# A change to a kernel

A Trainium2 kernel in raw Bass. Each change is traced through the code before it is run; then its result is given, and at the end why.

## The inputs

From the reference program:

~~~python
D_MODEL = 1024
BATCH = 1
SEQ = 512
DEPTH = 2
HEAD_DIM = 64
ROT_DIM = HEAD_DIM // 4
ROPE_THETA = 500000.0
NORM_EPS = 1e-6
Q_BLOCK = 128
D_FF = 2816
SB_HEADS = 4
NSA_HEADS = 8
NSA_GROUPS = 2
NSA_HPG = NSA_HEADS // NSA_GROUPS
NSA_CMP_LEN = 32
NSA_CMP_STRIDE = 16
NSA_CMP_HIDDEN = 2 * HEAD_DIM
NSA_SEL_LEN = 64
NSA_SEL_N = 16
NSA_WINDOW = 512
NSA_FORCED_SCORE = 1.0e4
DSA_HEADS = 4
DSA_IDX_HEADS = 8
DSA_IDX_DIM = 32
DSA_IDX_ROT = DSA_IDX_DIM // 4
DSA_TOPK = 256
SB_W = SB_HEADS * HEAD_DIM
NSA_QW = NSA_HEADS * HEAD_DIM
NSA_KVW = NSA_GROUPS * HEAD_DIM
DSA_QW = DSA_HEADS * HEAD_DIM
IN_WIDTHS = (SB_W, SB_W, SB_W,
             NSA_QW, NSA_KVW, NSA_KVW, NSA_KVW, NSA_KVW, NSA_KVW, NSA_KVW, 3 * NSA_HEADS,
             DSA_QW, HEAD_DIM, HEAD_DIM, DSA_IDX_HEADS * DSA_IDX_DIM, DSA_IDX_DIM, DSA_IDX_HEADS)
D_IN = sum(IN_WIDTHS)
DEPTH_2 = 1
HEADS_PER_GROUP = 8
DILATED_GROUPS = ((128, 1), (512, 4), (2048, 16))
N_GROUPS = len(DILATED_GROUPS)
def setup_inputs(seed=0):
    out = dict(first_inputs(seed))
    for name, value in second_inputs(seed + 1).items():
        if name != "x":
            out[name + "_2"] = value
    return out
def setup_inputs(seed=0):
    import zlib
    import numpy as np
    out = dict(_drawn_inputs(seed))
    spreads = {}
    factors = {'ffn1_norm': 2.922,
     'nsa_q_norm': 8.0,
     'nsa_k_norm': 8.0,
     'dsa_q_norm': 8.0,
     'dsa_k_norm': 8.0,
     'ffn2_norm': 4.012,
     'b_glu_2': 24.033,
     'b_conv_ln_2': 24.805,
     'rel_bias_table_2': 8.0,
     'g_pre_mix_2': 8.0,
     'b_dw_2': 31.689,
     'g_conv_ln_2': 8.0,
     'b_conv_out_2': 37.349,
     'g_post_mix_2': 8.0,
     'g_pre_ffn_2': 7.27,
     'g_post_ffn_2': 8.0}
    for name, (base, spread) in spreads.items():
        noise = np.random.default_rng([zlib.crc32(name.encode()), seed]).standard_normal(out[name].shape)
        drawn = base * np.exp(spread * noise) if base else spread * noise
        out[name] = jnp.asarray(drawn.astype(out[name].dtype))
    for name, factor in factors.items():
        out[name] = (out[name] * factor).astype(out[name].dtype)
    return out
~~~

## The kernel

This version passes the check below. Parts that the changes do not touch are left out, as marked.

~~~python
import math
import itertools
from contextlib import ExitStack
import numpy as np
import concourse.bass as bass
from concourse import mybir
P = 128
F32 = mybir.dt.float32
F32R = mybir.dt.float32r
ALU = mybir.AluOpType
ACT = mybir.ActivationFunctionType
AX = mybir.AxisListType
D, S, L = 1024, 512, 2
KD = D // P
# ... lines 15 to 20 left out
UNIT = 8 * P
SLOTS = 4
AHEAD = 3
GATE_UNITS, GATE_SLOTS = 16, 2
FFN_UNITS = 2 * FT + KD * 3
HD, G, SB_H = 64, 2, 4
STRIDE, NC = 16, 32
IDX_D = 32
# ... lines 29 to 31 left out
NG, NH2, CW = 3, 8, 31
CU = S + CW - 1
BW = 640
B2_WIDTHS = dict(b_value=KD, b_gate=KD, b_dw=KD, w_dw=KD * CW, g_ln=KD, b_ln=KD, b_conv_out=KD, g_post_mix=KD, g_post_ffn=KD)
B2 = {n: (sum(list(B2_WIDTHS.values())[:i]), w) for i, (n, w) in enumerate(B2_WIDTHS.items())}
B2_COLS = sum(B2_WIDTHS.values())
SBUF_END = 229344
class Place:
    def __init__(self, nc, start):
        self.nc, self.at, self.most = nc, start, start
    def tensor(self, name, cols, dtype=F32):
        t = self.nc.alloc_sbuf_tensor_at(name, [P, cols], dtype, offset=self.at)
        self.at += -(-cols * 4 // 32) * 32
        assert self.at <= 229368, (name, self.at)
        return t
def program(nc, A, out, layers=L, dumps=()):
    n_units = A["units"].shape[0]
    fixed = Place(nc, 16512)
# ... lines 50 to 52 left out
    h_hi = fixed.tensor("h_hi", KD * S, F32R)
    h_lo = fixed.tensor("h_lo", KD * S, F32R)
    raw = [fixed.tensor(f"unit_raw{s}", UNIT) for s in range(SLOTS)]
    w_hi, w_lo = [], []
    for i in range(SLOTS):
        if i == GATE_SLOTS:
            w_idle_at = fixed.at
        w_hi.append(fixed.tensor(f"unit_hi{i}", UNIT, F32R))
        w_lo.append(fixed.tensor(f"unit_lo{i}", UNIT, F32R))
    cst = fixed.tensor("constants", A["constants"].shape[1])
    gains = fixed.tensor("gains", A["gains"].shape[1])
# ... lines 64 to 69 stand in the diff
    ident, ones = cst[:, 0:P], cst[:, P:2 * P]
    inv_d_sq = cst[:, 2 * P:3 * P]
    inv_d = inv_d_sq[:, 0:1]
    arena = fixed.at
# ... lines 74 to 82 left out
    o_hi = part3.tensor("o_hi", KD * S, F32R)
    o_lo = part3.tensor("o_lo", KD * S, F32R)
    m_hi = part3.tensor("m_hi", KD * S, F32R)
    m_lo = part3.tensor("m_lo", KD * S, F32R)
# ... lines 87 to 119 left out
    cmp_t, gate_z = idle.tensor("cmp_t", 256), idle.tensor("gate_z", S)
# ... lines 121 to 146 left out
    b2 = nc.alloc_sbuf_tensor_at("block2_columns", [P, B2_COLS], F32, offset=SBUF_END - B2_COLS * 4)
# ... lines 148 to 152 left out
    u_conv = blk.tensor("u_conv", KD * CU)
    merge = Place(nc, blk.at)
    m_lo2 = merge.tensor("m_lo2", KD * S, F32R)
    ya = nc.alloc_sbuf_tensor_at("ya", [P, KD * S], F32, offset=merge.at)
    m_hi2 = merge.tensor("m_hi2", KD * S, F32R)
    c_hi_at = merge.at
# ... lines 159 to 165 stand in the diff
    o_hi2 = split_o.tensor("o_hi2", 4 * S, F32R)
    v2 = blk.tensor("v2", TB * NG * 512)
    qk = [blk.tensor(f"qk{i}", 6 * S) for i in range(2)]
# ... lines 169 to 173 left out
    y_mix = nc.alloc_sbuf_tensor_at("y_mix", [P, KD * S], F32, offset=c_hi_at)
    x_kept = nc.dram_tensor("x_kept", (P, KD * S), F32, kind="Internal").ap()
    gates_kept = nc.dram_tensor("gates_kept", (GATE_UNITS, P, S), F32, kind="Internal").ap()
    bias_once = nc.dram_tensor("bias_once", (NG * NH2, BW), F32, kind="Internal").ap()
    bias_dram = nc.dram_tensor("bias_rows", (NG * NH2, P * BW), F32, kind="Internal").ap()
    def bc(name, i):
        return b2[:, B2[name][0] + i:B2[name][0] + i + 1]
    def tile(t, k, n=S):
        return t[:, k * n:(k + 1) * n]
    bank = [nc.alloc_psum_tensor(f"bank{i}", [P, S], F32) for i in range(8)]
# ... lines 184 to 188 left out
    unit_hi, unit_lo, unit_used = sem("unit_hi_done"), sem("unit_lo_done"), sem("unit_used")
    arrived, released = sem("arrived"), sem("released")
    passed = sem("passed")
    gate_sent = sem("gate_sent")
    stored, x_final, x_final_pool = sem("stored"), sem("x_final"), sem("x_final_pool")
    bias_made, bias_stored = sem("bias_made"), sem("bias_stored")
    bias_in = [sem(f"bias_in{i}") for i in range(2)]
    s = {}
    for n in ("gains_in bias_tab_in bias_mm bias_out_a bias_out_v glu qk_out o_out conv job_parts mean centred c_norm c_val c_hi c_lo ya_out x_post y_norm "
              "sq_summed stat_sum stat_std stat_rs stat_diag rstd h_f32 h_hi h_lo "
              "dve_step x_val x_hi x_lo pad sb_out v_out t_out turned roped small_out hid cmp_mm cmp_keys cmp_turned mixer_in zn head_sum head_std gates vcb_zero x_sent x_back gate_z ab_scaled sig_in0 sig_in1 "
              "job_red job_sc job_exp job_tr job_pv pt_out ring_in ring_out o_part gate up sig_ab rs_out hid_n hid_tr split_hi split_lo coef cmp_scaled sb_z sb_sp sb_c sb_w sb_o sb_d sb_zm sb_abs sb_e sb_ln idx_acc "
              "cmp_exp cmp_sub merged_o o_hi o_lo o_tr sig branches part_sum m_val m_hi m_lo "
              "silu prod act_hi act_lo x_new sq zeroed ssq_add").split():
        s[n] = sem(n)
# ... lines 204 to 206 left out
    def fence(e, f):
        e.drain().then_inc(arrived, 1)
        if e is nc.gpsimd:
            e.wait_ge(arrived, 4 * f + 4)
            e.sem_inc(passed, 1)
# ... lines 212 to 214 left out
        e.sem_inc(passed, 1)
    def split_hi(act, r, u):
        act.wait_ge(raw_full[u % SLOTS], 16 * (r + u // SLOTS + 1))
        if not isinstance(r, int) or r * SLOTS + u >= SLOTS:
            act.wait_ge(unit_used, SLOTS * r + u - (SLOTS - 1) + 1)
        nc.scalar.activation(w_hi[u % SLOTS][:], raw[u % SLOTS][:], ACT.Copy).then_inc(unit_hi, 1)
    def split_lo(dve, r, u):
        dve.wait_ge(unit_hi, SLOTS * r + u + 1)
        nc.vector.tensor_tensor(w_lo[u % SLOTS][:], raw[u % SLOTS][:], w_hi[u % SLOTS][:].bitcast(F32),
                                ALU.subtract).then_inc(unit_lo, 1)
    def three(out_ap, w_h, w_l, r_h, r_l, first, last):
        nc.tensor.matmul(out_ap, w_h, r_h, start=first, stop=False)
        nc.tensor.matmul(out_ap, w_h, r_l, start=False, stop=False)
        return nc.tensor.matmul(out_ap, w_l, r_h, start=False, stop=last)
    def unit_product(pe, r, u, dst, hi, lo, k0=0, n=8, first=True, last=True, late=None, each=None):
        pe.wait_ge(unit_lo, SLOTS * r + u + 1)
        for k in range(n):
            w = slice(k * P, (k + 1) * P)
            if late is not None and k == n - 1:
                pe.wait_ge(late, n)
            if each is not None:
                pe.wait_ge(each, k + 1)
            mm = three(dst, w_hi[u % SLOTS][:, w], w_lo[u % SLOTS][:, w], tile(hi, k0 + k), tile(lo, k0 + k),
                       first and k == 0, last and k == n - 1)
        mm.then_inc(unit_used, 1)
    SPREAD_AT = 5
    def unit_part(pe, r, u, dst, first, end):
        if first == 0:
            pe.wait_ge(unit_lo, SLOTS * r + u + 1)
        for k in range(first, end):
            w = slice(k * P, (k + 1) * P)
            mm = three(dst[:], w_hi[u % SLOTS][:, w], w_lo[u % SLOTS][:, w], tile(h_hi, k), tile(h_lo, k), k == 0, k == KD - 1)
        if end == KD:
            mm.then_inc(unit_used, 1)
# ... lines 249 to 255 left out
    def sum_pe(pe):
        pe.wait_ge(consts_loaded, 16)
        for b in range(TB):
            mm = nc.tensor.matmul(bank[7][:, b:b + 1], ssq[:, b * P:(b + 1) * P], inv_d, start=True, stop=True)
        mm.then_inc(s["stat_sum"], 1)
# ... lines 261 to 272 left out
    def stats_act(act, use, eps, sums=None):
        act.wait_ge(s["stat_sum"], use + 1)
        nc.scalar.activation(tiny[:, 0:TB], bank[7][:, 0:TB] if sums is None else sums[:, 0:TB], ACT.Sqrt, bias=eps).then_inc(s["stat_std"], 1)
    def stats_dve(dve, use):
        dve.wait_ge(s["stat_std"], use + 1)
        nc.vector.reciprocal(tiny[:, 4:4 + TB], tiny[:, 0:TB]).then_inc(s["stat_rs"], 1)
        dve.wait_ge(s["stat_rs"], use + 1)
        for b in range(TB):
            nc.vector.tensor_scalar(diag[:, b * P:(b + 1) * P], ident, tiny[:, 4 + b:5 + b], None,
                                    ALU.mult).then_inc(s["stat_diag"], 1)
        dve.wait_ge(s["rstd"], use + 1)
    def scaled_hi(act, xk, hk, gain):
        nc.scalar.activation(hk, xk, ACT.Copy, scale=gain).then_inc(s["h_hi"], 1)
# ... lines 286 to 289 left out
    def ffn_pe(pe, f, r, post=False):
# ... lines 291 to 336 left out
    def ffn_act(act, f, r, g=None, last=False):
# ... lines 338 to 363 left out
    def ffn_dve(dve, f, r, g=None, last=False):
# ... lines 365 to 369 left out
        dve.sem_inc(s["x_new"], 2)
# ... lines 371 to 416 left out
    def sum_squares(pool, use=0):
# ... lines 418 to 420 left out
            nc.gpsimd.tensor_tensor(ssq[:], ssq[:], sq[m % 2][:], ALU.add).then_inc(s["ssq_add"], 1)
# ... lines 422 to 424 left out
    def natural_unit(pe, r, u, banks, k0, nk, cols, first, last, read=None):
# ... lines 426 to 603 left out
    def mix1_dve(dve, f, r):
# ... lines 605 to 643 left out
        for u in range(32):
# ... lines 645 to 667 left out
            for c in range(3):
                for pair, at in enumerate((14, 15)):
# ... lines 670 to 675 left out
                    for b in blocks:
                        last = normalise(4 * c + b, zn[b], every, n, gn[:, c * 512:c * 512 + n * HD],
                                         cos16[:, b * 16:(b + 1) * 16], sin16[:, b * 16:(b + 1) * 16])
                        if c == 2:
                            link(last)
                            last = rope(zn[b][:, 128:512], every, 12, IDX_D, 4, cos8[:, b * 8:(b + 1) * 8], sin8[:, b * 8:(b + 1) * 8])
# ... lines 682 to 732 left out
        b, at = divmod(q, JOBS)
        uses = [("turn", *tile_of(q))] if tile_of(q) else []
# ... lines 735 to 757 left out
    gate_pieces, gate_end, at = {}, {0: -1}, 24 + GATE_FIRST
# ... lines 759 to 790 left out
    def mix2_pe(pe, f, r):
# ... lines 792 to 807 left out
        def turn(n, kb):
            pe.wait_ge(s["job_exp"], 4 * n + 4)
            dst = ring(("turn", n, kb))
            for c in range(4):
                mm = nc.tensor.transpose(dst[:, c * P:(c + 1) * P], prob[n % 2][:, c * S + kb * P:c * S + (kb + 1) * P], ident)
            mm.then_inc(s["ring_in"], 1)
# ... lines 814 to 840 left out
        def index(b, h):
            n, rows = (b + 1) * P, slice(32 * (h % 4), 32 * (h % 4) + 32)
            nc.tensor.matmul(ring(("index", b, h))[:, 0:n], heads_t[rows, (9 + h // 4) * S + b * P:(9 + h // 4) * S + (b + 1) * P],
                             heads_t[rows, 11 * S:11 * S + n], start=True, stop=True).then_inc(s["ring_in"], 1)
# ... lines 845 to 955 left out
            nc.scalar.activation(qk_hi_tile(t), tile(heads_t, t), ACT.Copy).then_inc(s["split_hi"], 1)
# ... lines 957 to 971 left out
                src = arrives(("turn", *tile_of(q)))
# ... lines 973 to 1099 left out
                dve.sem_inc(s["o_out"], 1)
# ... lines 1101 to 1122 left out
            nc.vector.tensor_tensor(tile(qk_lo, t), tile(heads_t, t), qk_hi_tile(t).bitcast(F32), ALU.subtract).then_inc(s["split_lo"], 1)
        dve.wait_ge(s["split_hi"], 10)
        nc.vector.tensor_tensor(kc_lo[:], kc_t[:], kc_hi[:].bitcast(F32), ALU.subtract).then_inc(s["split_lo"], 1)
# ... lines 1126 to 1181 left out
    def mix3_act(act, f, r, gn_col, l):
        def gates_in(m):
            if m == 0:
                act.wait_ge(gate_sent, 16 * GATE_UNITS * l + 16 * GATE_UNITS)
            act.dma_start(sig_ab[m % 2][:].rearrange("p (e t) -> p e t", e=2),
                          gates_kept[2 * m:2 * m + 2].rearrange("e p t -> p e t")).then_inc(s[f"sig_in{m % 2}"], 16)
        fence(act, f)
        for t in range(KD):
            nc.scalar.activation(tile(o_hi, t), tile(o_t, t), ACT.Copy).then_inc(s["o_hi"], 1)
# ... lines 1191 to 1208 left out
            nc.scalar.activation(tile(m_hi, m), val[0][:], ACT.Copy).then_inc(s["m_hi"], 1)
# ... lines 1210 to 1229 left out
        dve.sem_inc(s["x_new"], 2)
# ... lines 1231 to 1233 left out
            nc.vector.tensor_tensor(tile(o_lo, t), tile(o_t, t), tile(o_hi, t).bitcast(F32), ALU.subtract).then_inc(s["o_lo"], 1)
# ... lines 1235 to 1250 left out
            nc.vector.tensor_tensor(sig_c[m % 3][:], sig_c[m % 3][:], branch_bank(m, 2)[:], ALU.mult).then_inc(s["branches"], 1)
# ... lines 1252 to 1254 left out
            nc.vector.tensor_tensor(val[0][:], part[0][:], sig_c[m % 3][:], ALU.add).then_inc(s["m_val"], 1)
            dve.wait_ge(s["m_hi"], m + 1)
            nc.vector.tensor_tensor(tile(m_lo, m), val[0][:], tile(m_hi, m).bitcast(F32), ALU.subtract).then_inc(s["m_lo"], 1)
# ... lines 1258 to 1266 left out
                nc.vector.tensor_tensor(x[:, a], x[:, a], bank[3 + t % 2][:], ALU.add).then_inc(s["x_new"], 1)
# ... lines 1268 to 1272 left out
    def bias_rows_pe(pe):
        pe.wait_ge(s["bias_tab_in"], 32)
        for g in range(NG):
# ... lines 1276 to 1278 left out
            nc.tensor.matmul(bank[2 * g + 1][0:NH2, 0:P], lhs, hot[:, 512:BW], start=True, stop=True).then_inc(s["bias_mm"], 1)
    def bias_loads_act(act):
        act.dma_start(bias_tab[0:33, :], A["bias_table"]).then_inc(s["bias_tab_in"], 16)
        act.dma_start(one_hot[0:33, :], A["bias_one_hot"]).then_inc(s["bias_tab_in"], 16)
    def bias_rows_act(act):
        for g in range(NG):
            act.wait_ge(s["bias_mm"], g + 1)
            row = bias_row[0:NH2, g * BW:(g + 1) * BW]
            nc.scalar.activation(row[:, 0:512], bank[2 * g][0:NH2, :], ACT.Copy)
            nc.scalar.activation(row[:, 512:BW], bank[2 * g + 1][0:NH2, 0:P], ACT.Copy).then_inc(s["bias_out_a"], 1)
    def bias_rows_pool(pool):
        for g in range(NG):
            pool.wait_ge(s["bias_out_a"], g + 1)
            pool.dma_start(bias_once[g * NH2:(g + 1) * NH2], bias_row[0:NH2, g * BW:(g + 1) * BW]).then_inc(bias_made, 16)
    def bias_copies_pool(pool, l):
        n = NG * NH2 // L
        pool.wait_ge(bias_made, 16 * NG)
        rows = bias_once[bass.ds(n * l, n)].unsqueeze(1).to_broadcast([n, P, BW])
# ... lines 1297 to 1302 stand in the diff
    def job2(n):
        return n // 8, n // 4, n % 4
    def qk_tile(p, h, i):
        return slice(64 * (h % 2), 64 * (h % 2) + 64), qk[p % 2], i * S
    def blk1_pe(pe, f, r):
        pe.wait_ge(s["h_lo"], 2)
# ... lines 1309 to 1368 left out
        def slot(p, t):
            if 0 <= t - 2 < 8:
                pv(8 * p + t - 2)
            if t < 8:
                sc(8 * p + t)
            if 0 <= t - 1 < 8:
                tr(8 * p + t - 1)
        for p in range(PAIRS):
            for i in range(6):
                u = 28 + 6 * p + i
                pe.wait_ge(s["v_out"], 3 * TB)
                if 6 * p + i >= 2:
                    pe.wait_ge(s["qk_out"], 6 * p + i - 1)
                pe.wait_ge(unit_lo, SLOTS * r + u + 1)
                for k in range(KD):
                    w = slice(k * P, (k + 1) * P)
                    mm = three(bank[i % 2][:], w_hi[u % SLOTS][:, w], w_lo[u % SLOTS][:, w], tile(h_hi, k), tile(h_lo, k),
                               k == 0, k == KD - 1)
                    if k == 3 and p > 0:
                        slot(p - 1, 2 * i)
# ... lines 1389 to 1396 stand in the diff
        stats_act(act, 0, eps_col[:, 0:1])
        for u in range(12):
            split_hi(act, r, u + AHEAD)
            if u >= 8:
                act.wait_ge(unit_used, SLOTS * r + u + 1 + 1)
                for k in (2 * u - 16, 2 * u - 15):
                    act.wait_ge(s["h_f32"], k + 1)
                    nc.scalar.activation(tile(h_hi, k), val[k % 2][:], ACT.Copy).then_inc(s["h_hi"], 1)
            if u % 4 == 3:
                g = u // 4
                act.wait_ge(s["stat_rs"], 1)
                act.wait_ge(unit_used, SLOTS * r + u + 1 + 1)
# ... lines 1409 to 1412 left out
        for u in range(12, 28):
            c, j = divmod(u - 12, 2)
            split_hi(act, r, u + AHEAD)
            if j == 1:
                act.wait_ge(unit_used, SLOTS * r + u + 1 + 1)
# ... lines 1418 to 1420 left out
        def slot(p, t):
            if not 1 <= t <= 8:
                return
            n = 8 * p + t - 1
            b = n % 4
            (c0, c1, c2), width = spans(b)
            act.wait_ge(s["job_red"], n + 1)
            if n >= 1:
                act.wait_ge(s["job_tr"], n)
            nc.scalar.activation(prob2[:, 0:width], neg_s2[:, 0:width], ACT.Exp, scale=-1.0, bias=neg_m2[:, n:n + 1],
                                 accum_out=den2[:, n:n + 1]).then_inc(s["job_exp"], 1)
            act.wait_ge(s["job_tr"], n + 1)
            if n >= 1:
                act.wait_ge(s["job_pv"], n)
            for g, (at, w) in enumerate((c0, c1, c2)):
                a = nc.scalar.activation(prob_t2[:, at:at + w], bank[5 + g][:, 0:w], ACT.Copy)
            a.then_inc(s["pt_out"], 1)
        for p in range(PAIRS):
            for i in range(6):
                u = 28 + 6 * p + i
                split_hi(act, r, u + AHEAD)
                if p > 0:
                    slot(p - 1, 2 * i)
                act.wait_ge(unit_used, SLOTS * r + u + 1 + 1)
                if p >= 2 and i == 0:
                    act.wait_ge(s["job_pv"], 8 * (p - 1))
                nc.scalar.activation(qk[p % 2][:, i * S:(i + 1) * S], bank[i % 2][:], ACT.Copy,
# ... lines 1448 to 1455 stand in the diff
        nc.vector.tensor_copy(ssq[:], bank[6][:]).then_inc(s["rs_out"], 1)
        dve.wait_ge(s["rs_out"], 1)
        def normalised(k):
            if k >= 2:
                dve.wait_ge(s["h_lo"], k - 1)
            g = 3 * L * KD + k
            nc.vector.scalar_tensor_tensor(out=val[k % 2][:], in0=tile(x, k), scalar=gains[:, g:g + 1], in1=ssq[:],
                                           op0=ALU.mult, op1=ALU.mult).then_inc(s["h_f32"], 1)
        def normalised_lo(k):
            dve.wait_ge(s["h_hi"], k + 1)
            nc.vector.tensor_tensor(tile(h_lo, k), val[k % 2][:], tile(h_hi, k).bitcast(F32), ALU.subtract).then_inc(s["h_lo"], 1)
        taps = [(c, k) for c in range(KD) for k in range(CW)]
        at = [0]
        def convolve(count, tiles):
            while count > 0 and at[0] < len(taps) and taps[at[0]][0] < tiles:
                c, k = taps[at[0]]
                u0 = c * CU
                w = bc("w_dw", c * CW + k)
                if at[0] > 0:
                    dve.wait_ge(s["conv"], at[0])
                if k == 0:
                    dve.wait_ge(s["glu"], c + 1)
                    ins = nc.vector.tensor_scalar(val[0][:], u_conv[:, u0:u0 + S], w, bc("b_dw", c), ALU.mult, ALU.add)
                else:
                    dst = val[0][:] if k < CW - 1 else u_conv[:, u0 + CW - 1:u0 + CU]
                    ins = nc.vector.scalar_tensor_tensor(out=dst, in0=u_conv[:, u0 + k:u0 + k + S], scalar=w, in1=val[0][:],
                                                         op0=ALU.mult, op1=ALU.add)
                ins.then_inc(s["conv"], 1)
                at[0] += 1
                count -= 1
# ... lines 1486 to 1504 left out
        def slot(p, t):
            if 0 <= t - 2 < 8:
                n = 8 * p + t - 2
                _, h, b = job2(n)
                dve.wait_ge(s["job_pv"], n + 1)
                nc.vector.reciprocal(rden2[:, n:n + 1], den2[:, n:n + 1]).then_inc(s["dve_step"], 1)
                dve.wait_ge(s["dve_step"], n + 1)
                nc.vector.tensor_scalar(o2[:, b * 512 + h * HD:b * 512 + (h + 1) * HD], o_bank, rden2[:, n:n + 1], None,
                                        ALU.mult).then_inc(s["o_out"], 1)
            if t < 8:
                n = 8 * p + t
                _, h, b = job2(n)
                dve.wait_ge(s["job_sc"], n + 1)
                dve.wait_ge(bias_in[h % 2], 16 * 3 * (h // 2 + 1))
                if n >= 1:
                    dve.wait_ge(s["job_exp"], n)
                for g, (c0, w) in enumerate(spans(b)[0]):
                    off = (256, 768, 1280)[g]
                    ins = nc.vector.tensor_tensor_reduce(out=neg_s2[:, c0:c0 + w], in0=bank[2 + g][:, 0:w],
                                                         in1=bias_t[h % 2][:, off - w:off], scale=-1.0, scalar=3e38,
                                                         op0=ALU.add, op1=ALU.min, accum_out=neg_m3[:, g:g + 1])
                ins.then_inc(s["job_parts"], 1)
                dve.wait_ge(s["job_parts"], n + 1)
                nc.vector.tensor_reduce(neg_m2[:, n:n + 1], neg_m3[:, 0:3], AX.X, ALU.min).then_inc(s["job_red"], 1)
                dve.wait_ge(s["job_red"], n + 1)
        for p in range(PAIRS):
            for i in range(6):
                u = 28 + 6 * p + i
                split_lo(dve, r, u + AHEAD)
                for half in range(2):
# ... lines 1535 to 1543 stand in the diff
        pool.wait_ge(bias_stored, 16 * L)
        for h in range(NH2):
            if h >= 2:
                pool.wait_ge(s["job_red"], 4 * (h - 1))
            for g in range(NG):
                src = bias_dram[g * NH2 + h][P - 1:P - 1 + P * (BW - 1)].rearrange("(a w) -> a w", w=BW - 1)
# ... lines 1550 to 1636 stand in the diff
            if m >= 2:
                act.wait_ge(s["sq_summed"], m - 1)
            nc.scalar.activation(sq[m % 2][:], tile(y_mix, m), ACT.Square).then_inc(s["sq"], 1)
        stats_act(act, 1, eps_col[:, 0:1], bank[5])
        for k in range(KD):
            act.wait_ge(s["x_post"], k + 1)
            g = (3 * L + 1) * KD + k
            scaled_hi(act, tile(x, k), tile(h_hi, k), gains[:, g:g + 1])
            if k >= 2:
                act.wait_ge(s["sq_summed"], KD - 1 + k - 1)
# ... lines 1647 to 1654 stand in the diff
            nc.vector.tensor_tensor(tile(o_lo2, t), bank[t % 2][:], tile(o_hi2, t).bitcast(F32), ALU.subtract).then_inc(s["o_lo"], 1)
        dve.wait_ge(s["mean"], 1)
# ... lines 1657 to 1665 stand in the diff
                    dve.wait_ge(s["c_lo"], k - 1)
                nc.vector.scalar_tensor_tensor(out=val[k % 2][:], in0=u_conv[:, k * CU + CW - 1:(k + 1) * CU],
                                               scalar=bc("g_ln", k), in1=bank[6][:], op0=ALU.mult, op1=ALU.mult).then_inc(s["c_norm"], 1)
            if k >= 1:
# ... lines 1670 to 1696 stand in the diff
                if k >= 2:
                    dve.wait_ge(s["x_post"], k - 1)
                nc.vector.scalar_tensor_tensor(out=val[k % 2][:], in0=tile(y_mix, k), scalar=bc("g_post_mix", k), in1=bank[6][:],
                                               op0=ALU.mult, op1=ALU.mult).then_inc(s["y_norm"], 1)
# ... lines 1701 to 1703 left out
    def blk2_pool(pool, f):
        fence(pool, f)
        nc.gpsimd.memset(ssq[:], 0.0).then_inc(s["ssq_add"], 2)
        sum_squares(pool)
        for k in range(KD):
            pool.wait_ge(s["y_norm"], k + 1)
            nc.gpsimd.tensor_tensor(tile(x, k), tile(x, k), val[k % 2][:], ALU.add).then_inc(s["x_post"], 1)
# ... lines 1711 to 1725 left out
    PER_LAYER, PHASES = 52, 5
    R2, F2 = L * PER_LAYER, L * PHASES
    with nc.Block() as block:
        @block.sync
        def _(sp):
# ... lines 1731 to 1738 left out
            with sp.Fori(1, n_units // SLOTS) as r:
                for q in range(SLOTS):
                    sp.wait_ge(unit_lo, SLOTS * r + q - (SLOTS - 1))
# ... lines 1742 to 1750 left out
        def _(pe):
            pe.sem_inc(unit_used, 1)
            bias_rows_pe(pe)
            with pe.Fori(0, L) as l:
                r, f = l * PER_LAYER, l * PHASES
                ffn_pe(pe, f, r)
                mix1_pe(pe, f + 1, r + 17)
                mix2_pe(pe, f + 2, r + 25)
# ... lines 1759 to 1766 stand in the diff
            bias_rows_act(act)
            act.wait_ge(gains_loaded, 16)
            for m in range(KD):
                act.wait_ge(loaded[m // 2], 16)
                scaled_hi(act, tile(x, m), tile(h_hi, m), gains[:, m:m + 1])
                if m >= 3:
                    act.wait_ge(s["ssq_add"], m - 2)
                nc.scalar.activation(sq[m % 2][:] if m else ssq[:], tile(x, m), ACT.Square).then_inc(s["sq"], 1)
# ... lines 1775 to 1778 left out
            with act.Fori(0, L) as l:
                r, f = l * PER_LAYER, l * PHASES
                ffn_act(act, f, r, 3 * KD * l + KD)
                mix1_act(act, f + 1, r + 17, l)
                mix2_act(act, f + 2, r + 25, l)
# ... lines 1784 to 1791 stand in the diff
            nc.vector.memset(eps_col[:, 1:2], LN_EPS)
            dve.wait_ge(gains_loaded, 16)
            for m in range(KD):
                dve.wait_ge(loaded[m // 2], 16)
                scaled_lo(dve, tile(x, m), tile(h_hi, m), tile(h_lo, m), gains[:, m:m + 1], m + 1)
                if m == 1:
                    split_lo(dve, 0, 0)
                if m >= 1:
                    dve.wait_ge(s["sq"], m + 1)
                    if m >= 2:
                        dve.wait_ge(s["ssq_add"], m - 1)
                    nc.vector.tensor_tensor(ssq[:], ssq[:], sq[m % 2][:], ALU.add).then_inc(s["ssq_add"], 1)
# ... lines 1804 to 1806 left out
            with dve.Fori(0, L) as l:
                r, f = l * PER_LAYER, l * PHASES
                ffn_dve(dve, f, r, 3 * KD * l + KD)
                mix1_dve(dve, f + 1, r + 17)
                mix2_dve(dve, f + 2, r + 25)
# ... lines 1812 to 1819 stand in the diff
            with pool.Fori(0, L) as l:
                f = l * PHASES
                ffn_pool(pool, f)
# ... lines 1823 to 1833 left out
def whole_units(w):
    return column_tiles(w).reshape(-1, P, UNIT)
def gate_up_units(w):
    return w.reshape(KD, P, 2, FT, P).transpose(3, 2, 1, 0, 4).reshape(2 * FT, P, UNIT)
def down_units(w):
    tiles = column_tiles(w)
# ... lines 1840 to 1843 left out
def natural_units(w):
    q = w.shape[1] // 512
    return w.reshape(4, 2, P, q, 512).transpose(3, 0, 2, 1, 4).reshape(4 * q, P, UNIT)
# ... lines 1847 to 1852 left out
def mixer_units(a, l):
    w, parts, at = a["w_in"][l], {}, 0
# ... lines 1855 to 1867 left out
    branches = whole_units(np.concatenate([a["w_br_a"][l], heads_b, a["w_br_c"][l]], 0))
    merge = [gates[2, :2]]
# ... lines 1870 to 1874 left out
def block2_units(a):
    w = a["w_in_2"][0]
    aw = NG * NH2 * HD
    q, k, v = w[:, :aw], w[:, aw:2 * aw], w[:, 2 * aw:3 * aw]
    glu, ga, gc = w[:, 3 * aw:3 * aw + 2 * D], w[:, 3 * aw + 2 * D:3 * aw + 3 * D], w[:, 3 * aw + 3 * D:]
    glu = whole_units(glu).reshape(2, KD, P, UNIT).transpose(1, 0, 2, 3).reshape(2 * KD, P, UNIT)
# ... lines 1881 to 1888 stand in the diff
    w2 = a["nsa_cmp_w2"][l].transpose(1, 0, 2).reshape(P, 2 * HD)
    pos = a["nsa_cmp_pe"][l].reshape(2, 2, STRIDE, HD).transpose(3, 0, 1, 2).reshape(HD, 4 * STRIDE)
    return np.concatenate([np.broadcast_to(row, (P, len(row))), w2, np.concatenate([pos, pos])], 1)
def rope_table(pos, rot):
    inv = (np.float32(500000.0) ** (-np.arange(0, rot, 2, dtype=np.float32) / np.float32(rot))).astype(np.float32)
# ... lines 1894 to 1953 left out
~~~

## The check

Each version is built for the chip and then run in the instruction-level simulator with its race detector on. The run must end, and the outputs must be finite and agree with the reference within bounds. A version can fail by a data race, a semaphore race, a deadlock, NaN or inf, wrong values, a read of memory that it has not written, or a refusal by the build. The simulator fills memory that was never written with NaN and refuses most reads of bytes that still belong to an earlier tile. The race detector takes semaphore waits and drains, with what follows from them, as order. Queue order serves between TensorE's matmuls and transposes, except in the row-tile case below; on another engine it does not order a compute instruction's write after an earlier compute instruction's read, whatever the distance. It also counts as data races, when nothing orders them, two engines on one PSUM bank and 32-partition quadrant, reads included; two matmuls from different row tiles of one tiling mode into one bank and quadrant; and two Pool instructions in which different Q7 cores both read or both write the same 16 partitions, the cores being counted from each operand's start partition. A wait on an engine's compute instruction covers its earlier compute instructions. Most reads of SBUF or PSUM bytes last written under another tensor's name are refused, padding included.

## Change 1, to the kernel above

~~~diff
--- before.py
+++ after.py
@@ -64,6 +64,7 @@
     tiny = fixed.tensor("norm_small", 8)
     eps_col = fixed.tensor("eps_col", 2)
     val = [fixed.tensor(f"val{i}", S) for i in range(2)]
+    sq_at = fixed.at
     sq = [fixed.tensor(f"sq{i}", S) for i in range(2)]
     ssq = fixed.tensor("ssq", S)
     diag = val[0]
@@ -159,7 +160,8 @@
     c_hi = merge.tensor("c_hi", KD * S, F32R)
     c_lo = merge.tensor("c_lo", KD * S, F32R)
     o_lo2 = nc.alloc_sbuf_tensor_at("o_lo2", [P, 4 * S], F32R, offset=merge.at)
-    sig2 = [merge.tensor(f"sig2_{i}", S) for i in range(2)]
+    sig2 = [merge.tensor(f"sig2_{i}", 2 * S) for i in range(3)]
+    sig2.append(nc.alloc_sbuf_tensor_at("sig2_3", [P, 2 * S], F32, offset=sq_at))
     part2_ = [merge.tensor(f"part2_{i}", S) for i in range(2)]
     o2 = blk.tensor("o2", TB * NH2 * HD)
     split_o = Place(nc, blk.at)
@@ -1297,6 +1299,12 @@
         pool.dma_start(bias_dram[bass.ds(n * l, n)].rearrange("h (a w) -> h a w", w=BW), rows).then_inc(bias_stored, 16)
     PAIRS = NH2 // 2
     VB = ([0, 1, 2, 3], [4, 5, 6, 7], [0, 1, 2, 3])
+    GATES2, TAIL_FIRST = 8, 28 + 6 * PAIRS
+    BLK1_GROUPS, BLK2_GROUPS = 15, 7
+    TAIL_SLOTS = 10
+    SENT_BASE = 16 * GATE_UNITS * L
+    def tail_slots(e, k):
+        return [t for t in range(TAIL_SLOTS) if (2 * t + 1) * KD * GATES2 // (2 * TAIL_SLOTS) == KD * e + k]
     def spans(b):
         n0, n = min(b + 1, 2) * P, (b + 1) * P
         return ((0, n0), (n0, n), (n0 + n, n)), n0 + 2 * n
@@ -1389,8 +1397,21 @@
                 mm.then_inc(unit_used, 1)
                 if p > 0:
                     slot(p - 1, 2 * i + 1)
-        for t in range(10):
-            slot(PAIRS - 1, t)
+        for e in range(GATES2):
+            u = TAIL_FIRST + e
+            if e < 2:
+                pe.wait_ge(s["qk_out"], 6 * PAIRS - 1 + e)
+            else:
+                pe.wait_ge(s["gate_z"], e - 1)
+            pe.wait_ge(unit_lo, SLOTS * r + u + 1)
+            for k in range(KD):
+                w = slice(k * P, (k + 1) * P)
+                mm = three(bank[e % 2][:], w_hi[u % SLOTS][:, w], w_lo[u % SLOTS][:, w], tile(h_hi, k), tile(h_lo, k),
+                           k == 0, k == KD - 1)
+                if k == KD - 1:
+                    mm.then_inc(unit_used, 1)
+                for t in tail_slots(e, k):
+                    slot(PAIRS - 1, t)
     def blk1_act(act, f, r):
         fence(act, f)
         act.dma_start(b2[:], A["block2_columns"]).then_inc(s["mixer_in"], 16)
@@ -1448,8 +1469,17 @@
                                      scale=QS if i % 2 == 0 else 1.0).then_inc(s["qk_out"], 1)
                 if p > 0:
                     slot(p - 1, 2 * i + 1)
-        for t in range(10):
-            slot(PAIRS - 1, t)
+        act.wait_ge(s["glu"], KD)
+        for e in range(GATES2):
+            u = TAIL_FIRST + e
+            split_hi(act, r, u + AHEAD)
+            for k in range(KD):
+                for t in tail_slots(e, k):
+                    slot(PAIRS - 1, t)
+            act.wait_ge(unit_used, SLOTS * r + u + 1 + 1)
+            if e >= 2:
+                act.wait_ge(gate_sent, SENT_BASE + 16 * (e - 1))
+            nc.scalar.activation(sq[e % 2][:], bank[e % 2][:], ACT.Copy).then_inc(s["gate_z"], 1)
     def blk1_dve(dve, f, r):
         fence(dve, f)
         stats_dve(dve, 0)
@@ -1535,9 +1565,12 @@
                     if p > 0:
                         slot(p - 1, 2 * i + half)
                     convolve(3, KD)
-        for t in range(10):
-            slot(PAIRS - 1, t)
-            convolve(3, KD)
+        for e in range(GATES2):
+            split_lo(dve, r, TAIL_FIRST + e + AHEAD)
+            for k in range(KD):
+                for t in tail_slots(e, k):
+                    slot(PAIRS - 1, t)
+                    convolve(3, KD)
         convolve(1000, KD)
     def blk1_pool(pool, f):
         fence(pool, f)
@@ -1550,87 +1583,156 @@
                 lo = 256 if g == 0 else 0
                 off = (0, 256, 768)[g]
                 pool.dma_start(bias_t[h % 2][:, off:off + 512 - lo], src[:, lo:512]).then_inc(bias_in[h % 2], 16)
+        for e in range(GATES2):
+            pool.wait_ge(s["gate_z"], e + 1)
+            if e >= 1:
+                pool.wait_ge(gate_sent, SENT_BASE + 16 * e)
+            pool.dma_start(gates_kept[e], sq[e % 2][:]).then_inc(gate_sent, 16)
+    CONV_UNIT = (8, 9, 12, 15, 16, 17, 18, 19)
+    GATES_AT = {2: (10, 11), 3: (13, 14)}
+    GATE_BANKS = ((2, 0), (1, 3), (2, 0), (1, 3))
+    MIX_FIRST = 20
+    def conv_bank(m):
+        return bank[4 + m % 2]
+    def sig_count(m):
+        return 2 * m + 2 if m < 4 else 8 + m - 3
+    def sig_of(m):
+        return sig2[m % 2 if m not in (4, 5) else m - 2]
     def blk2_pe(pe, f, r):
+        unit_product(pe, r, 0, bank[2][:], h_hi, h_lo)
         fence(pe, f)
-        for k in range(KD):
-            mm = nc.tensor.matmul(bank[5][:], inv_d_sq, u_conv[:, k * CU + CW - 1:(k + 1) * CU], start=(k == 0), stop=(k == KD - 1))
-        mm.then_inc(s["mean"], 1)
-        for t in range(4):
+        def turn(t):
             if t >= 2:
                 pe.wait_ge(s["o_lo"], t - 1)
             for b in range(TB):
                 mm = nc.tensor.transpose(bank[t % 2][:, b * P:(b + 1) * P], o2[:, b * 512 + t * P:b * 512 + (t + 1) * P], ident)
             mm.then_inc(s["o_tr"], 1)
-        pe.wait_ge(s["o_lo"], 4)
-        for u in range(4):
+        def attention_out(u, no, banks, free):
             pe.wait_ge(unit_lo, SLOTS * r + u + 1)
             for i in range(2):
-                if 2 * u + i >= 2:
-                    pe.wait_ge(s["ya_out"], 2 * u + i - 1)
+                if free[i]:
+                    pe.wait_ge(s["ya_out"], free[i])
                 for k in range(4):
+                    if no == 0 and i == 0:
+                        pe.wait_ge(s["o_lo"], max(k, 1) + 1)
                     w = slice((4 * i + k) * P, (4 * i + k + 1) * P)
-                    mm = three(bank[i][:], w_hi[u][:, w], w_lo[u][:, w], tile(o_hi2, k), tile(o_lo2, k), k == 0, k == 3)
+                    mm = three(bank[banks[i]][:], w_hi[u % SLOTS][:, w], w_lo[u % SLOTS][:, w], tile(o_hi2, k), tile(o_lo2, k), k == 0, k == 3)
             mm.then_inc(unit_used, 1)
-            if u == 2:
-                pe.wait_ge(s["ssq_add"], 2 + KD)
-                sum_pe(pe)
+        turn(0)
+        turn(1)
+        for k in range(KD):
+            mm = nc.tensor.matmul(bank[5][:], inv_d_sq, u_conv[:, k * CU + CW - 1:(k + 1) * CU], start=(k == 0), stop=(k == KD - 1))
+        mm.then_inc(s["mean"], 1)
+        turn(2)
+        turn(3)
+        attention_out(1, 0, (0, 1), (0, 0))
+        attention_out(2, 1, (3, 4), (0, 0))
+        pe.wait_ge(s["ssq_add"], 2 + KD)
+        sum_pe(pe)
+        pe.wait_ge(s["ya_out"], 2)
+        unit_part(pe, r, 3, bank[0], 0, SPREAD_AT)
         spread_pe(pe, 0)
-        pe.wait_ge(s["ya_out"], KD)
-        with pe.Fori(0, 2) as i:
-            for t in range(4):
-                pe.wait_ge(s["m_val"], 4 * i + t + 1)
-                for j in range(3):
-                    hi, lo = (c_hi, c_lo) if j == 2 else (h_hi, h_lo)
-                    if j == 2:
-                        pe.wait_ge(s["c_lo"], KD)
-                    unit_product(pe, r + 1 + 3 * i, 3 * t + j, bank[3 * (t % 2) + j][:], hi, lo)
+        unit_part(pe, r, 3, bank[0], SPREAD_AT, KD)
+        attention_out(4, 2, (1, 3), (2, 3))
+        attention_out(5, 3, (4, 5), (4, 4))
+        pe.wait_ge(s["ya_out"], 5)
+        unit_product(pe, r, 6, bank[1][:], h_hi, h_lo)
+        pe.wait_ge(s["ya_out"], 6)
+        unit_product(pe, r, 7, bank[3][:], h_hi, h_lo)
+        for m in range(KD):
+            for j, u in enumerate(GATES_AT.get(m, ())):
+                pe.wait_ge(s["sig"], 2 * m - 4 + j + 1)
+                unit_product(pe, r, u, bank[GATE_BANKS[m][j]][:], h_hi, h_lo)
+            if m < 2:
+                pe.wait_ge(s["ya_out"], 7 + m)
+            else:
+                pe.wait_ge(s["branches"], m - 1)
+            unit_product(pe, r, CONV_UNIT[m], conv_bank(m)[:], c_hi, c_lo, each=s["c_lo"] if m == 0 else None)
         pe.wait_ge(s["m_lo"], KD - 1)
         for m in range(KD):
             pe.wait_ge(s["x_new"], m + 1)
-            unit_product(pe, r + 7 + m // 4, m % 4, bank[6 + m % 2][:], m_hi2, m_lo2, late=s["m_lo"])
+            unit_product(pe, r, MIX_FIRST + m, bank[6 + m % 2][:], m_hi2, m_lo2, late=s["m_lo"])
             if m >= 1:
                 tile_sum_pe(pe, m - 1, KD + m, bank[5], s["sq_summed"])
         tile_sum_pe(pe, KD - 1, 2 * KD, bank[5], s["stat_sum"])
         spread_pe(pe, 1)
     def blk2_act(act, f, r):
+        def gates_in(m):
+            act.dma_start(sig_of(m)[:].rearrange("p (e t) -> p e t", e=2),
+                          gates_kept[2 * m - 8:2 * m - 6].rearrange("e p t -> p e t")).then_inc(s[f"sig_in{m % 2}"], 16)
         fence(act, f)
         for t in range(4):
             act.wait_ge(s["o_tr"], t + 1)
             nc.scalar.activation(tile(o_hi2, t), bank[t % 2][:], ACT.Copy).then_inc(s["o_hi"], 1)
+        act.wait_ge(gate_sent, SENT_BASE + 16 * GATES2)
         def square(k):
             act.wait_ge(s["centred"], k + 1)
             act.wait_ge(s["ssq_add"], k + 1)
             nc.scalar.activation(sq[k % 2][:], u_conv[:, k * CU + CW - 1:(k + 1) * CU], ACT.Square).then_inc(s["sq"], 1)
-        def attention_out(u):
+        def attention_out(u, no, banks):
             act.wait_ge(unit_used, SLOTS * r + u + 1 + 1)
             for i in range(2):
-                nc.scalar.activation(tile(ya, 2 * u + i), bank[i][:], ACT.Copy).then_inc(s["ya_out"], 1)
-        split_hi(act, r, AHEAD)
-        for u, tiles in enumerate(((0, 1, 2), (3, 4, 5), (6, 7))):
-            for k in tiles:
-                square(k)
-            attention_out(u)
-            split_hi(act, r, u + 1 + AHEAD)
+                nc.scalar.activation(tile(ya, 2 * no + i), bank[banks[i]][:], ACT.Copy).then_inc(s["ya_out"], 1)
+        def sigmoids(m):
+            if m < 4:
+                act.wait_ge(unit_used, SLOTS * r + (GATES_AT[m][1] if m in GATES_AT else 7) + 1 + 1)
+                if m >= 2:
+                    act.wait_ge(s["branches"], m - 1)
+                for j in range(2):
+                    nc.scalar.activation(sig_of(m)[:, j * S:(j + 1) * S], bank[GATE_BANKS[m][j]][:], ACT.Sigmoid).then_inc(s["sig"], 1)
+            else:
+                act.wait_ge(s[f"sig_in{m % 2}"], 16 * (m // 2 - 1))
+                nc.scalar.activation(sig_of(m)[:], sig_of(m)[:], ACT.Sigmoid).then_inc(s["sig"], 1)
+        split_hi(act, r, 3)
+        for k in range(KD):
+            square(k)
+            if k == 4:
+                attention_out(1, 0, (0, 1))
+                split_hi(act, r, 4)
+        gates_in(4)
+        attention_out(2, 1, (3, 4))
+        split_hi(act, r, 5)
         stats_act(act, 0, eps_col[:, 1:2])
+        gates_in(5)
+        split_hi(act, r, 6)
         for k in range(KD):
             act.wait_ge(s["c_norm"], k + 1)
             nc.scalar.activation(val[k % 2][:], val[k % 2][:], ACT.Silu, bias=bc("b_ln", k)).then_inc(s["c_val"], 1)
             act.wait_ge(s["c_val"], k + 1)
             nc.scalar.activation(tile(c_hi, k), val[k % 2][:], ACT.Copy).then_inc(s["c_hi"], 1)
-            if k == 0:
-                attention_out(3)
-        with act.Fori(0, 2) as i:
-            for t in range(4):
-                for j in range(3):
-                    split_hi(act, r + 1 + 3 * i, 3 * t + j + AHEAD)
-                    if j < 2:
-                        act.wait_ge(unit_used, SLOTS * (r + 1 + 3 * i) + 3 * t + j + 1 + 1)
-                        act.wait_ge(s["branches"], 4 * i + t + 1)
-                        nc.scalar.activation(sig2[j][:], bank[3 * (t % 2) + j][:], ACT.Sigmoid).then_inc(s["sig"], 1)
-                act.wait_ge(s["m_val"], 4 * i + t + 3)
-                nc.scalar.activation(m_hi2[:, bass.ds(4 * i * S + t * S, S)], val[t % 2][:], ACT.Copy).then_inc(s["m_hi"], 1)
+            if k == 1:
+                split_hi(act, r, 7)
+            if k == 4:
+                attention_out(4, 2, (1, 3))
+                split_hi(act, r, 8)
+            if k == 7:
+                attention_out(5, 3, (4, 5))
+                split_hi(act, r, 9)
+                split_hi(act, r, 10)
+        act.wait_ge(unit_used, SLOTS * r + 3 + 1 + 1)
+        sigmoids(0)
+        sigmoids(1)
+        for u in range(8, MIX_FIRST):
+            split_hi(act, r, u + AHEAD)
+            m = CONV_UNIT.index(u) if u in CONV_UNIT else None
+            if m in GATES_AT:
+                sigmoids(m)
+            if u == 10:
+                sigmoids(4)
+                sigmoids(5)
+            if u == 13:
+                gates_in(6)
+            if u == 14:
+                sigmoids(6)
+            if u == 16:
+                gates_in(7)
+            if u == 17:
+                sigmoids(7)
+            if m is not None:
+                act.wait_ge(s["m_val"], m + 1)
+                nc.scalar.activation(tile(m_hi2, m), val[m % 2][:], ACT.Copy).then_inc(s["m_hi"], 1)
         for m in range(KD):
-            split_hi(act, r + 7 + m // 4, m % 4 + AHEAD)
+            split_hi(act, r, MIX_FIRST + m + AHEAD)
             act.wait_ge(s["x_new"], m + 3)
             if m == 0:
                 act.wait_ge(s["ssq_add"], KD + 2)
@@ -1647,8 +1749,6 @@
             nc.scalar.activation(sq[k % 2][:], tile(x, k), ACT.Square).then_inc(s["sq"], 1)
     def blk2_dve(dve, f, r):
         fence(dve, f)
-        dve.sem_inc(s["m_val"], 2)
-        dve.sem_inc(s["branches"], 1)
         dve.sem_inc(s["x_new"], 2)
         for t in range(4):
             dve.wait_ge(s["o_hi"], t + 1)
@@ -1657,9 +1757,10 @@
         for k in range(KD):
             uk = u_conv[:, k * CU + CW - 1:(k + 1) * CU]
             nc.vector.tensor_tensor(uk, uk, bank[5][:], ALU.subtract).then_inc(s["centred"], 1)
-        for u in range(AHEAD):
-            split_lo(dve, r, u + AHEAD)
-        stats_dve(dve, 0)
+        for u in range(3, 7):
+            split_lo(dve, r, u)
+            if u == 5:
+                stats_dve(dve, 0)
         for k in range(KD + 1):
             if k < KD:
                 if k >= 2:
@@ -1670,27 +1771,28 @@
                 dve.wait_ge(s["c_hi"], k)
                 nc.vector.tensor_tensor(tile(c_lo, k - 1), val[(k - 1) % 2][:], tile(c_hi, k - 1).bitcast(F32),
                                         ALU.subtract).then_inc(s["c_lo"], 1)
-            if k == 0:
-                split_lo(dve, r, 2 * AHEAD)
-        with dve.Fori(0, 2) as i:
-            for t in range(4):
-                for j in range(3):
-                    split_lo(dve, r + 1 + 3 * i, 3 * t + j + AHEAD)
-                dve.wait_ge(unit_used, SLOTS * (r + 1 + 3 * i) + 3 * t + 3 + 1)
-                dve.wait_ge(s["sig"], 8 * i + 2 * t + 2)
-                a = bass.ds(4 * i * S + t * S, S)
-                nc.vector.tensor_tensor(part2_[0][:], sig2[0][:], ya[:, a], ALU.mult)
-                nc.vector.scalar_tensor_tensor(out=part2_[1][:], in0=bank[3 * (t % 2) + 2][:], scalar=b2[:, bass.ds(B2["b_conv_out"][0] + 4 * i + t, 1)],
-                                               in1=sig2[1][:], op0=ALU.add, op1=ALU.mult).then_inc(s["branches"], 1)
-                dve.wait_ge(s["branches"], 4 * i + t + 2)
-                nc.vector.tensor_tensor(val[t % 2][:], part2_[0][:], part2_[1][:], ALU.add).then_inc(s["m_val"], 1)
-                dve.wait_ge(s["m_hi"], 4 * i + t + 1)
-                nc.vector.tensor_tensor(m_lo2[:, a], val[t % 2][:], m_hi2[:, a].bitcast(F32), ALU.subtract).then_inc(s["m_lo"], 1)
-        with dve.Fori(0, 2) as i:
-            for t in range(4):
-                split_lo(dve, r + 7 + i, t + AHEAD)
-                dve.wait_ge(unit_used, SLOTS * (r + 7 + i) + t + 1 + 1)
-                nc.vector.tensor_copy(y_mix[:, bass.ds(4 * i * S + t * S, S)], bank[6 + t % 2][:]).then_inc(s["x_new"], 1)
+            if k in (3, 6):
+                split_lo(dve, r, 7 + k // 6)
+        split_lo(dve, r, 9)
+        split_lo(dve, r, 10)
+        for u in range(8, MIX_FIRST):
+            split_lo(dve, r, u + AHEAD)
+            if u not in CONV_UNIT:
+                continue
+            m = CONV_UNIT.index(u)
+            dve.wait_ge(unit_used, SLOTS * r + u + 1 + 1)
+            dve.wait_ge(s["sig"], sig_count(m))
+            nc.vector.tensor_tensor(part2_[0][:], sig_of(m)[:, 0:S], tile(ya, m), ALU.mult)
+            nc.vector.scalar_tensor_tensor(out=part2_[1][:], in0=conv_bank(m)[:], scalar=bc("b_conv_out", m),
+                                           in1=sig_of(m)[:, S:2 * S], op0=ALU.add, op1=ALU.mult).then_inc(s["branches"], 1)
+            dve.wait_ge(s["branches"], m + 1)
+            nc.vector.tensor_tensor(val[m % 2][:], part2_[0][:], part2_[1][:], ALU.add).then_inc(s["m_val"], 1)
+            dve.wait_ge(s["m_hi"], m + 1)
+            nc.vector.tensor_tensor(tile(m_lo2, m), val[m % 2][:], tile(m_hi2, m).bitcast(F32), ALU.subtract).then_inc(s["m_lo"], 1)
+        for m in range(KD):
+            split_lo(dve, r, MIX_FIRST + m + AHEAD)
+            dve.wait_ge(unit_used, SLOTS * r + MIX_FIRST + m + 1 + 1)
+            nc.vector.tensor_copy(tile(y_mix, m), bank[6 + m % 2][:]).then_inc(s["x_new"], 1)
         stats_dve(dve, 1)
         for k in range(KD + 1):
             if k < KD:
@@ -1759,8 +1861,8 @@
                 mix3_pe(pe, f + 3, r + 29)
                 ffn_pe(pe, f + 4, r + 35)
             blk1_pe(pe, F2, R2)
-            blk2_pe(pe, F2 + 1, R2 + 13)
-            ffn_pe(pe, F2 + 2, R2 + 22, post=True)
+            blk2_pe(pe, F2 + 1, R2 + BLK1_GROUPS)
+            ffn_pe(pe, F2 + 2, R2 + BLK1_GROUPS + BLK2_GROUPS, post=True)
         @block.scalar
         def _(act):
             bias_loads_act(act)
@@ -1784,8 +1886,8 @@
                 mix3_act(act, f + 3, r + 29, 3 * KD * l + 2 * KD, l)
                 ffn_act(act, f + 4, r + 35, 3 * KD * l + 3 * KD)
             blk1_act(act, F2, R2)
-            blk2_act(act, F2 + 1, R2 + 13)
-            ffn_act(act, F2 + 2, R2 + 22, last=True)
+            blk2_act(act, F2 + 1, R2 + BLK1_GROUPS)
+            ffn_act(act, F2 + 2, R2 + BLK1_GROUPS + BLK2_GROUPS, last=True)
         @block.vector
         def _(dve):
             nc.vector.memset(eps_col[:, 0:1], EPS)
@@ -1812,8 +1914,8 @@
                 mix3_dve(dve, f + 3, r + 29, 3 * KD * l + 2 * KD)
                 ffn_dve(dve, f + 4, r + 35, 3 * KD * l + 3 * KD)
             blk1_dve(dve, F2, R2)
-            blk2_dve(dve, F2 + 1, R2 + 13)
-            ffn_dve(dve, F2 + 2, R2 + 22, last=True)
+            blk2_dve(dve, F2 + 1, R2 + BLK1_GROUPS)
+            ffn_dve(dve, F2 + 2, R2 + BLK1_GROUPS + BLK2_GROUPS, last=True)
         @block.gpsimd
         def _(pool):
             bias_rows_pool(pool)
@@ -1881,8 +1983,11 @@
     qk = np.stack([whole_units(q).reshape(NG, NH2 // 2, P, UNIT), whole_units(k).reshape(NG, NH2 // 2, P, UNIT)], 1)
     qk = qk.transpose(2, 0, 1, 3, 4).reshape(-1, P, UNIT)
     ao = column_tiles(a["w_attn_out_2"][0]).reshape(4, 2, P, 4, P).transpose(0, 2, 1, 3, 4).reshape(4, P, UNIT)
-    merge = np.stack([whole_units(ga), whole_units(gc), whole_units(a["w_conv_out_2"][0])], 1).reshape(-1, P, UNIT)
-    return [natural_units(v), glu, qk, ao, merge, whole_units(a["w_mix_out_2"][0])]
+    ga, gc, conv = whole_units(ga), whole_units(gc), whole_units(a["w_conv_out_2"][0])
+    tail = np.stack([ga[4:], gc[4:]], 1).reshape(-1, P, UNIT)
+    merge = np.stack([ga[0], ao[0], ao[1], gc[0], ao[2], ao[3], ga[1], gc[1], conv[0], conv[1], ga[2], gc[2], conv[2], ga[3], gc[3],
+                      *conv[3:]])
+    return [natural_units(v), glu, qk, tail, merge, whole_units(a["w_mix_out_2"][0])]
 def mixer_gains(a, l):
     q, k, dq, dk = a["nsa_q_norm"][l], a["nsa_k_norm"][l], a["dsa_q_norm"][l], a["dsa_k_norm"][l]
     row = np.concatenate([q] * 8 + [k[1]] * 2 + [k[2]] * 2 + [dq] * 4 + [dk] * 2 + [k[0]] * 2)
~~~

### Trace

1. Hunks in order.
   - `sq_at` records the offset of `sq[0]`.
   - `sig2` becomes three tensors of 2*S columns, plus `sig2_3` laid over `sq[0..1]`. `part2_` moves 8192 bytes up.
   - New constants: `GATES2=8`, `TAIL_FIRST=52`, group counts 15 and 7, `SENT_BASE=512`, `tail_slots`.
   - blk1 on PE, ACT, DVE and Pool: eight gate products in banks 0/1 are interleaved with the last pair's slots, copied to `sq`, and sent to `gates_kept` (`gate_z`, `gate_sent`).
   - blk2: new unit order, `CONV_UNIT`, `GATES_AT`, `GATE_BANKS`, `sig_count`, `sig_of`. Unit 0 runs before the fence. Loops are unrolled, and the `m_val`/`branches` pre-increments are dropped.
   - Callers take the new group bases; the host packing changes.

2. Unit counts. blk1 has 52+8 = 60 units, which is 15 groups. The merge list is ga0, ao0, ao1, gc0, ao2, ao3, ga1, gc1, conv0, conv1, ga2, gc2, conv2, ga3, gc3, conv3..7: 20 units. With 8 mix units that is 28, or 7 groups. 15+7 = 22 = the old 13+9. Units 8, 9, 12 and 15..19 are the conv units, as `CONV_UNIT` says.

3. Space. Relative to the end of `u_conv`: `m_lo2` 0..16384, `m_hi2`/`ya` to 32768, `c_hi` to 49152, `c_lo` to 65536, `sig2_0..2` to 77824, `part2_` to 81920. The starting offset depends on left-out lines, so the total against `b2` at 229344-1248 = 228096 cannot be formed.

4. Do the tail slots all run? (2t+1)*64//20 gives 3, 9, 16, 22, 28, 35, 41, 48, 54, 60 for t=0..9: all ten are placed, in rising order, the same on PE, ACT and DVE.

5. Can the tail deadlock? ACT at e splits unit 55+e, which needs unit 51+e used; PE finishes that before its trip e. ACT's slot t needs `job_red` from DVE's slot t-1. PE's `tr(t-1)` needs ACT's slot t, which stands before ACT's `unit_used` wait of the same trip. DVE's split waits only for ACT's split at the head of the trip. Pool issues all bias loads first; its last wait is `job_red` 24, met by pair 2. No cycle appears.

6. Bank and `sq` reuse in the tail. PE e=0 waits `qk_out` 23, which is the bank 0 copy; e=1 waits 24. From e=2, `gate_z` e-1 covers copy e-2. ACT's copy e waits `gate_sent` 512+16(e-1), so DMA e-2 has ended. Pool keeps one DMA in flight through `pool.wait_ge(gate_sent, SENT_BASE + 16 * e)`, so no count mixes two DMAs.

7. Does blk2 write `sq` before the last gate DMAs have read it? `act.wait_ge(gate_sent, SENT_BASE + 16 * GATES2)` stands before the first `square`. The same wait orders `gates_in` after the `gates_kept` writes.

8. `sig2_3` over `sq`: `gates_in(5)` follows `stats_act(act, 0, ...)`, whose `stat_sum` comes from `sum_pe` after `ssq_add` 10. Pool has then read every square. `sigmoids(5)` reads bytes that the DMA wrote under `sig2_3`, after `sig_in1` 16. Closed, given that `s` semaphores restart at each fence; the clearing lines are left out, but absolute counts such as `s["ssq_add"], 2 + KD` imply it.

9. Unit 0 writes bank 2 before the fence. DVE's score reads of bank 2 end with `job_red`, which ACT awaits before the `job_exp` that leads to the last PE slot. Where `o_bank` lies is left out, so its reading by DVE cannot be checked against this write.

10. blk2 banks. `attention_out(4, 2, (1, 3), (2, 3))` and `attention_out(5, 3, (4, 5), (4, 4))` wait for the ACT copies of the former contents; units 6 and 7 wait `ya_out` 5 and 6; units 8 and 9 wait 7 and 8. The `o_lo2` overlay on `sig2_0`/`sig2_1` is safe for the first sigmoids, since m=0 waits `unit_used` past unit 7.

11. Does `sig_count` match the order in which ACT raises `sig`? ACT before the loop runs `sigmoids(0)` and `sigmoids(1)`, two increments each: `sig` = 4. At u=8 and u=9, m is 0 and 1, not in `GATES_AT`. At u=10, `if u == 10:` runs `sigmoids(4)` and `sigmoids(5)`, one increment each: 5, then 6. At u=12, `sigmoids(2)`: 7 and 8. At u=14, `sigmoids(6)`: 9. At u=15, `sigmoids(3)`: 10 and 11. At u=17, `sigmoids(7)`: 12.

12. DVE waits `sig_count(m)`: m=0 → 2, m=1 → 4, m=2 → 6, m=3 → 8, m=4 → 9, 5 → 10, 6 → 11, 7 → 12. For m=2 the value 6 is reached by `sigmoids(4)` and `sigmoids(5)`, before `sigmoids(2)` has run. DVE then reads `sig_of(2)` = `sig2[0]` while ACT writes `sig2[0]`.

13. Does another wait put DVE's m=2 read behind that write? DVE at u=12 first does `split_lo(dve, r, 15)`, needing ACT's `split_hi` of 15; in ACT's trip u=12 that call stands before `sigmoids(m)`. Next is `unit_used` for unit 12. PE's m=2 units 10 and 11 wait `sig` 1 and 2, and unit 12 waits `branches` 1; none follows `sigmoids(2)`. The `m_hi` wait of m=2 comes after the read; that of m=1 was raised in trip u=9. Nothing closes it. In the other direction ACT waits only `branches` 1, which covers DVE's m=0 read, not m=2's. The two accesses to `sig2[0]` are unordered; the Trainium skill's overview says engines run in parallel and synchronise only through semaphores.

14. m=3 repeats it: DVE needs 8, reached by `sigmoids(2)`, while `sigmoids(3)` raises 10 and 11 on `sig2[1]`. m=4 and m=5 are ordered, since their sigmoids precede. m=6 needs 11 and its sigmoid raises 9; m=7 needs 12, correct. PE's own `sig` waits, 1..4, match `sigmoids(0)` and `sigmoids(1)`.

15. Is it a semaphore race instead? All blk2 `sig` increments come from ACT in its program order, so the wait has one determinate meeting increment; it is merely too small. The fault lies in the memory.

16. Forecast: the early sigmoids of m=4 and m=5 break the counts for m=2 and m=3. The race on `sig2[0]` between ACT's sigmoid and DVE's `tensor_tensor` holds on every schedule as a missing order; stale gate values would follow from it. The unseen `o_bank` and the space total stay open but secondary. A data race is expected first.

Verdict before the run: it fails with a data race (chance of passing: 4 in 100).

### Result

The version failed with a data race.

~~~text
PsumBankConflict: PSUM bank conflict (core 0): Activation READ(bank0) and the earlier PE WRITE(bank0) both use PSUM bank 0, partitions 0-31, and nothing orders them: the earlier instruction is PE instruction #14151 and engine Activation is only synchronized with PE instructions through #14143.
Prior Instruction I-7352 :  PE Matmult wait:S[o_lo]>=2 out=[dt.float32@bank0_set:[[512, 128], [1, 512]]] in=[dt.float32r@o_hi2_161_set+512:[[2048, 128], [1, 512]], dt.float32r@unit_hi1_58_set+128:[[1024, 128], [1, 128]]] start_tensor_calc=False stop_tensor_calc=False tile_size=(128, 128) tile_position=(0, 0) 
Current Instruction I-11255 : ACT Activation wait:S[o_tr]>=3 out=[dt.float32r@o_hi2_161_set+1024:[[2048, 128], [1, 512]]] in=[dt.float32@bank0_set:[[512, 128], [1, 512]], 0, 1, 0] func=ActivationFunctionType.Copy  update:S[o_hi]++1
~~~

## Trying a fix

PE's matmul #14151, waiting `o_lo` 2, is `attention_out(1, 0, ...)` at k=1: it writes bank 0. Activation's copy of `turn(2)`, waiting `o_tr` 3, still reads that bank. Its order reaches #14143, the end of `turn(2)`; four transposes of `turn(3)` and three products of k=0 follow. The added `max(k, 1) + 1` asks 2, 2, 3, 4, and `turn(3)` already waited for 2, so nothing protects `turn(2)`'s bank. The first write needs `o_lo` 3, which covers ACT's copy through `o_hi` 3 and DVE's subtraction. Waiting there keeps the staged start; bank 1 already follows `o_lo` 4. Separately, trace steps 12 to 14 hold: `sig_count` must give 8 and 11 for m=2 and 3. A table in ACT's real order mends it.

~~~diff
--- before.py
+++ after.py
@@ -1596,5 +1596,5 @@
         return bank[4 + m % 2]
     def sig_count(m):
-        return 2 * m + 2 if m < 4 else 8 + m - 3
+        return (2, 4, 8, 11, 5, 6, 9, 12)[m]
     def sig_of(m):
         return sig2[m % 2 if m not in (4, 5) else m - 2]
@@ -1615,5 +1615,5 @@
                 for k in range(4):
                     if no == 0 and i == 0:
-                        pe.wait_ge(s["o_lo"], max(k, 1) + 1)
+                        pe.wait_ge(s["o_lo"], max(k, 2) + 1)
                     w = slice((4 * i + k) * P, (4 * i + k + 1) * P)
                     mm = three(bank[banks[i]][:], w_hi[u % SLOTS][:, w], w_lo[u % SLOTS][:, w], tile(o_hi2, k), tile(o_lo2, k), k == 0, k == 3)
~~~

`o_lo` 3 puts bank 0's first product behind both readers of `turn(2)`; `turn(3)` needs only 2, so no cycle arises. The table matches ACT's increments 2, 4, then 5, 6, 8, 9, 11, 12. ACT's sigmoids of m=2 and 3 need only `branches` 1 and 2 and gate units already queued, so DVE's larger waits can be met. A later fault in the unrolled merge or in left-out lines remains possible, since the run stopped early in blk2. Chance of passing: 83 in 100.

The patched version passed the check.

The run confirms that the two edits together pass; the patched version was not run on a chip. It cures the bank 0 fault: the first product now starts after the third `o_lo`, which that bank needs. The table also supplies the counts that m=2 and m=3 lacked. The run that failed stopped before that place, so the hunk of `sig_count` was not tested alone.

## Why change 1 failed

The deciding rule comes from the check: two engines on one PSUM bank and quadrant race, reads included, unless something orders them. A wait that covers an operand does not by itself free the output bank.

Before the change `pe.wait_ge(s["o_lo"], 4)` stood ahead of every product and covered both.

A chip could be harmed: the k = 0 matmul with `start` can overwrite a tile not yet read, and where the two accesses meet in time the Trainium skill's PSUM page makes the collision a hardware error with wrong data.

The trace in hindsight. The trace reached its outcome by another cause: steps 11 to 13 decided it on `sig2[0]`, but the reported pair is in bank 0. Step 10 checked the `attention_out` calls of units 4 and 5 and skipped the first. Its words that these calls wait "for the ACT copies of the former contents" are false for bank 5, which held the mean, which DVE reads. That is still ordered, since ACT's squares, which wait for `centred`, stand ahead of `ya_out` 4, and PE's earlier wait for DVE's split of unit 3 covers it too.

Step 16 put the `sig` fault first; bank 0 comes earlier. By the code the `sig` fault of steps 12 to 14 is real, though no run reported it, and the patched version mends it. Steps 3, 8 and 9 rested on left-out lines; the patched version's pass settles them for the checker.

To carry over. When a full wait before a matmul group is split into per-tile waits, check each output bank as well as each operand: the first write must be ordered after every reader of what that bank still holds.
